# A change to a kernel

A Trainium2 kernel in raw Bass. Each change is traced through the code before it is run; then its result is given, and at the end why.

## The inputs

From the reference program:

~~~python
D_MODEL = 2048
BATCH = 1
SEQ = 256
DEPTH = 1
CHUNK = 64
Q_BLOCK = 128
FOX_HEADS = 8
FOX_HEAD_DIM = 128
DIFF_HEADS = 8
DIFF_QK_DIM = 64
DIFF_HEAD_DIM = 2 * DIFF_QK_DIM
ROPE_DIM = DIFF_QK_DIM // 4
ROPE_THETA = 500000.0
D_FF = 5504
CONV_WIDTH = 3
EPS = 1e-6
NEG_INF = -1e30
FOX_W = FOX_HEADS * FOX_HEAD_DIM
DIFF_W = DIFF_HEADS * DIFF_HEAD_DIM
MIX_W = FOX_W + DIFF_W
IN_COLS = 3 * FOX_W + FOX_HEADS + 3 * DIFF_W
kernel_name = "hybrid_fox_diffattn_convffn"
_drawn_inputs = setup_inputs
def setup_inputs(seed: int = 0) -> dict:
    key = jax.random.key(seed)
    ks = jax.random.split(key, 20)
    f32 = jnp.float32
    nrm = lambda k, shape, s: jax.random.normal(k, shape, f32) * s
    gain = lambda k, shape: 1.0 + 0.02 * jax.random.normal(k, shape, f32)
    return {
        "x": jax.random.normal(ks[0], (BATCH, SEQ, D_MODEL), f32),
        "norm1_g": gain(ks[1], (DEPTH, D_MODEL)),
        "w_in": nrm(ks[2], (DEPTH, D_MODEL, IN_COLS), D_MODEL ** -0.5),
        "b_forget": 3.0 + 0.5 * jax.random.normal(ks[3], (DEPTH, FOX_HEADS), f32),
        "fox_q_g": gain(ks[4], (DEPTH, FOX_HEAD_DIM)),
        "fox_k_g": gain(ks[5], (DEPTH, FOX_HEAD_DIM)),
        "diff_q_g": gain(ks[6], (DEPTH, DIFF_QK_DIM)),
        "diff_k_g": gain(ks[7], (DEPTH, DIFF_QK_DIM)),
        "lam_q1": nrm(ks[8], (DEPTH, DIFF_QK_DIM), 0.1),
        "lam_k1": nrm(ks[9], (DEPTH, DIFF_QK_DIM), 0.1),
        "lam_q2": nrm(ks[10], (DEPTH, DIFF_QK_DIM), 0.1),
        "lam_k2": nrm(ks[11], (DEPTH, DIFF_QK_DIM), 0.1),
        "diff_subln_g": gain(ks[12], (DEPTH, DIFF_HEAD_DIM)),
        "w_out": nrm(ks[13], (DEPTH, MIX_W, D_MODEL), MIX_W ** -0.5),
        "norm2_g": gain(ks[14], (DEPTH, D_MODEL)),
        "w_up": nrm(ks[15], (DEPTH, D_MODEL, 2 * D_FF), D_MODEL ** -0.5),
        "conv_w": nrm(ks[16], (DEPTH, CONV_WIDTH, 2 * D_FF), CONV_WIDTH ** -0.5),
        "conv_b": nrm(ks[17], (DEPTH, 2 * D_FF), 0.02),
        "w_down": nrm(ks[18], (DEPTH, D_FF, D_MODEL), D_FF ** -0.5),
    }
def setup_inputs(seed=0):
    import zlib
    import numpy as np
    out = dict(_drawn_inputs(seed))
    spreads = {}
    factors = {'norm1_g': 2.754,
     'fox_q_g': 8.0,
     'fox_k_g': 8.0,
     'diff_q_g': 4.749,
     'diff_k_g': 5.14,
     'lam_k1': 8.0,
     'lam_q2': 8.0,
     'diff_subln_g': 5.8,
     'norm2_g': 4.179,
     'conv_b': 4.385}
    for name, (base, spread) in spreads.items():
        noise = np.random.default_rng([zlib.crc32(name.encode()), seed]).standard_normal(out[name].shape)
        drawn = base * np.exp(spread * noise) if base else spread * noise
        out[name] = __import__('jax').numpy.asarray(drawn.astype(out[name].dtype))
    for name, factor in factors.items():
        out[name] = (out[name] * factor).astype(out[name].dtype)
    return out
~~~

## The kernel

This version passes the check below. Parts that the changes do not touch are left out, as marked.

~~~python
from contextlib import ExitStack
import numpy as np
import concourse.bass as bass
from concourse import mybir
F32 = mybir.dt.float32
F32R = mybir.dt.float32r
ALU = mybir.AluOpType
ACT = mybir.ActivationFunctionType
AX_X = mybir.AxisListType.X
P = 128
S, D, F = 256, 2048, 5504
H = 8
# ... lines 13 to 72 left out
def hybrid_layer_kernel(nc, xT_d, xtok_d, w0_d, win_d, wrest_d, const_d, row_d, vec_d, out_d):
# ... lines 74 to 76 left out
    with ExitStack() as ctx:
# ... lines 78 to 82 left out
        raw = sb("raw", RING * PW)
# ... lines 84 to 196 left out
        t_added, t_hi, t_lo, t_used = sem("t_added"), sem("t_hi"), sem("t_lo"), sem("t_used")
        s_added, s_hi, s_lo = sem("s_added"), sem("s_hi"), sem("s_lo")
# ... lines 199 to 237 left out
        def x1_block(o, m, blk, at=0, n=BLOCK):
# ... lines 239 to 248 left out
        def fresh(d):
            return d - FT not in KEPT
        def a_order():
            return [d for o in range(2) for d in SEVEN[o] if fresh(d)]
        def a_count(d):
            return a_order().index(d if fresh(d) else d - FT)
# ... lines 255 to 402 left out
        def _(pe):
# ... lines 404 to 622 left out
            def seven_pieces(d, o):
# ... lines 624 to 648 left out
                pe.wait_ge(s_lo, a_count(d) + 1)
                product(own[0][1], a_sum(3), b(1, 1))
                pe.wait_ge(t_lo, 2 * n + 1)
                product(shared_bank(o, 2), a_sum(0), b_sum(0), first, last)
                product(shared_bank(o, 3), a_sum(2), b_sum(1), first, last)
                pe.wait_ge(t_lo, 2 * n + 2)
# ... lines 655 to 687 left out
        def _(act):
# ... lines 689 to 1079 left out
            def down_split(s):
                d = s + 4
                split_hi(DOWN0 + d, d % RING, (DOWN0 + d) // RING + 1, PW if seven(d) is None else BLOCK)
                act_hi(d, d % FT, d % RING)
                if seven(d - 1) is not None:
                    if fresh(d - 1):
# ... lines 1086 to 1096 left out
        def _(dve):
# ... lines 1098 to 1133 left out
            def norm_apply(f, p, kind, v=None):
                n = 4 if kind == "fox" else 8
                w = 2 * M * HD // n
                v = p if v is None else v
# ... lines 1138 to 1253 left out
            def before_split(f, kind, b, at, trail=False, p_blocks=False):
                if b == at["scores"]:
                    row_maxima(f, kind)
                if b == at["scores"] + 1:
                    normalise(f, kind)
                    if p_blocks and at is not BLOCK_AT:
# ... lines 1260 to 1317 left out
            def frame(f, p, kind, next_kind, at=None, trail=False, last=False, forget=False, turn=False, spill=False,
                      p_blocks=True):
                for b in range(8):
# ... lines 1321 to 1323 left out
                    if b == 7:
                        norm_stats(f + 1, next_kind)
                        if p_blocks and at is BLOCK_AT:
# ... lines 1327 to 1470 left out
                dve.transpose(utT[:, at], ut[:, at]).then_inc(u_turned, 1)
            def conv_taps(pb, t, gate, par, tiles):
                i, c = pb * BATCH + t, 0 if gate else 4
                y, y1, n = conv_half(y1_t, t % 2, gate), conv_half(y2_t, t % 2, gate), t if gate else tiles + t
                dve.wait_ge(g_y2 if gate else v_y2, i + 1)
                dve.scalar_tensor_tensor(out=y1, in0=pre_conv(par, n, 1), scalar=tile(conv, i, 1, 8, c + 1),
                                         in1=y1, op0=ALU.mult, op1=ALU.add).then_inc(g_y1 if gate else v_y1, 1)
                dve.wait_ge(g_y1 if gate else v_y1, i + 1)
                if gate and not (isinstance(i, int) and i < 2):
                    dve.wait_ge(g_silu, i - 1)
                dve.scalar_tensor_tensor(out=y, in0=pre_conv(par, n, 0), scalar=tile(conv, i, 1, 8, c),
                                         in1=y1, op0=ALU.mult, op1=ALU.add).then_inc(g_y if gate else v_y, 1)
            def gate_times_value(pb, t):
                i = pb * BATCH + t
                dve.wait_ge(v_y, i + 1)
                dve.wait_ge(g_silu, i + 1)
                dve.tensor_tensor(tile(a_all, i), silu_t[:, t % 2 * S:(t % 2 + 1) * S], conv_half(y1_t, t % 2, False),
                                  ALU.mult).then_inc(a_done, 1)
            def up_steps(pb, s, par, tiles=BATCH):
                if s in (1, 2):
                    turn_up(pb, s - 1, tiles * P)
                if s >= 10:
                    conv_taps(pb, (s - 10) // 2, s % 2 == 0, par, tiles)
                if s in (13, 14):
                    gate_times_value(pb, s - 13)
            def late_steps(pb, s, par):
                if s in (0, 3):
                    conv_taps(pb, 3, s == 0, par, BATCH)
                if s in (4, 5):
                    gate_times_value(pb, s - 2)
            def tail_steps(f):
                if f in (9, 10):
                    turn_up(FULL, f - 9, LW)
                for j in range(3):
                    if f - j in CONV_TAIL:
                        pb, t, tiles = CONV_TAIL[f - j]
                        if j < 2:
                            conv_taps(pb, t, j == 0, pb % 2, tiles)
                        else:
                            gate_times_value(pb, t)
            def act_lo(d, kt, s):
                dve.wait_ge(a_hi, d + 1)
                ast = a_s[:, s * 2 * S:(s + 1) * 2 * S]
                dve.tensor_tensor(part(ast, 1), by_half(tile(a_all, kt)), part(f32(ast), 0), ALU.subtract).then_inc(a_lo, 1)
            def up_batch(nb, par, post=True, spill=True, ahead=UW, last=False):
                for s in range(KT):
                    if not post and s == 1:
                        x1_add(OUT_BLOCKS - 1)
                    split_lo(nb * KT + (UP0 + s + 4), s % RING, 2 * (ahead if s >= 12 else LW if last else UW))
                    if not post and s < 9:
                        x1_steps(OUT_BLOCKS - 2 + (s > 0), (s + 7) % 8)
                    if last and s >= 12:
                        act_lo(s - 12, s - 12, s % RING)
                    if spill:
                        late_steps(nb - 2, s, par)
                    if last and s in (1, 2):
                        turn_up(FULL - 1, s - 1, UW)
                    elif post and not last:
                        up_steps(nb - 1, s, 1 - par)
                    if not post and s == 8:
                        pads = uT[:].rearrange("p (n q) -> p n q", q=UB)[:, :, 0:2]
                        dve.wait_ge(piece_used, UP0)
                        dve.memset(pads, 0.0).then_inc(pad_set, 1)
                    if not post and s == 13:
                        dve.wait_ge(x1sq_done, M * OUT_BLOCKS)
                        dve.tensor_reduce(r2n[:], x1sum[:].rearrange("p (b m) -> p m b", m=M), AX_X, ALU.add).then_inc(x1sum_done, 1)
                        dve.wait_ge(x1sum_done, 1)
                        dve.tensor_scalar(r2_ms[:], r2n[:], 1.0 / D, EPS, ALU.mult, ALU.add).then_inc(r2_in, 1)
                        newton(r2[:], r2_ms[:], r2g[:], r2n[:], r2_guess, 1, r2_sq, r2_half, r2_ready)
            dve.wait_ge(conv_landed, 16)
            up_batch(0, 0, post=False, spill=False)
            dve.wait_ge(pad_set, 1)
            up_batch(1, 1, spill=False)
            up_batch(2, 0)
            with dve.Fori(1, 4) as i:
                up_batch(i * 2 + 1, 1)
                up_batch(i * 2 + 2, 0)
            up_batch(FULL - 1, 1, ahead=LW)
            up_batch(FULL, 0, last=True)
            def a_sums(d):
                n, kt = a_count(d), d % FT
                dve.wait_ge(a_done, kt + 2)
                dve.wait_ge(s_hi, n)
                if n == 0:
                    dve.wait_ge(piece_used, DOWN0)
                dve.tensor_tensor(s_raw(0), down_a(kt, 1), down_a(kt + 1, 1), ALU.add).then_inc(s_added, 1)
                dve.tensor_tensor(s_raw(2), down_a(kt, 0), down_a(kt, 1), ALU.subtract).then_inc(s_added, 1)
                dve.wait_ge(s_added, 4 * n + 1)
                dve.tensor_tensor(s_raw(1), s_raw(0), down_a(kt, 0), ALU.subtract).then_inc(s_added, 1)
            def a_last_sum(d):
                n, kt = a_count(d), d % FT
                dve.wait_ge(s_added, 4 * n + 3)
                dve.tensor_tensor(s_raw(3), down_a(kt + 1, 0), s_raw(1), ALU.subtract).then_inc(s_added, 1)
            def first_sums(d):
                n, s = seven(d), d % RING
                for k in range(2):
                    dve.wait_ge(raw_landed[s + k], ((DOWN0 + d) // RING + 1 - AHEAD // RING) * 16)
                dve.wait_ge(t_hi, 2 * n)
                right = raw[:, s * PW:(s + 2) * PW].rearrange("p (k c) -> p k c", k=2)[:, :, BLOCK:PW]
                left = slot(raw, s).rearrange("p (b c) -> p b c", b=2)
                dve.tensor_tensor(t_raw(0, 2).rearrange("p (b c) -> p b c", b=2), right, left, ALU.subtract).then_inc(t_added, 1)
            def second_sum(d):
                n, s = seven(d), d % RING
                dve.wait_ge(t_added, 3 * n + 1)
                dve.tensor_tensor(t_raw(2), slot(raw, s + 1, BLOCK, BLOCK), t_raw(0), ALU.subtract).then_inc(t_added, 1)
            def third_sum(d):
                n, s = seven(d), d % RING
                dve.wait_ge(t_added, 3 * n + 2)
                dve.tensor_tensor(t_raw(3), slot(raw, s + 1, BLOCK), t_raw(2), ALU.subtract).then_inc(t_added, 1)
            def sums_lo(n, first):
                dve.wait_ge(t_hi, 2 * n + (1 if first else 2))
                c = 0 if first else 2 * BLOCK
                dve.tensor_tensor(sums_lo_t[:, c:c + 2 * BLOCK], t_raw(c // BLOCK, 2),
                                  f32(sums_hi_t[:, c:c + 2 * BLOCK]), ALU.subtract).then_inc(t_lo, 1)
            def a_sums_lo(d):
                dve.wait_ge(s_hi, a_count(d) + 1)
                dve.tensor_tensor(a_sum_low(d), s_raw(0, 4), f32(a_sum_high(d)),
                                  ALU.subtract).then_inc(s_lo, 1)
            def down_split(s):
                d = s + 4
                before, at, behind, trail = [seven(c) for c in (d + 1, d, d - 1, d - 2)]
                if trail is not None:
# ... lines 1593 to 1598 stand in the diff
                    third_sum(d)
                if behind is not None:
# ... lines 1601 to 1611 stand in the diff
                m6, m5, m7 = [bank(shared_bank(o, i)) for i in (1, 2, 3)]
                if step == 0:
                    dve.wait_ge(m1_taken, 1 + count // 3)
                    dve.tensor_tensor(t_raw(1), m6, t_raw(0), ALU.add).then_inc(m_added, 1)
                    dve.tensor_tensor(x1[0][0], x1[0][0], t_raw(0), ALU.add).then_inc(x1_seven, 1)
                if step == 1:
                    dve.wait_ge(m_added, count + 1)
                    dve.tensor_tensor(t_raw(2), m5, t_raw(1), ALU.add).then_inc(m_added, 1)
                    dve.tensor_tensor(t_raw(3), m7, t_raw(1), ALU.add).then_inc(m_added, 1)
                if step == 2:
                    dve.wait_ge(m_added, count + 2)
                    dve.tensor_tensor(x1[0][1], x1[0][1], t_raw(2), ALU.add).then_inc(x1_seven, 1)
                    dve.tensor_tensor(x1[1][1], x1[1][1], t_raw(2), ALU.add).then_inc(x1_seven, 1)
                if step == 3:
                    dve.wait_ge(m_added, count + 3)
                    dve.tensor_tensor(x1[1][0], x1[1][0], t_raw(3), ALU.add).then_inc(x1_seven, 1)
                    dve.wait_ge(x1_seven, done + 3)
                    dve.tensor_tensor(x1[1][1], m7, x1[1][1], ALU.add).then_inc(x1_seven, 1)
            def add_x1(o, blocks):
                if SEVEN[o]:
                    dve.wait_ge(x1_seven, 5 * (o and bool(SEVEN[0])) + 5)
                for n, (m, blk) in blocks:
                    if n < 3 + o:
                        dve.wait_ge(tile_summed, 3 * o + n + 1)
                    else:
                        dve.wait_ge(piece_used, DOWN0 + FT)
                    x1 = x1_block(o, m, blk)
                    dve.tensor_tensor(x1, bank(down_bank(o, m, blk)), x1, ALU.add).then_inc(o_done, 1)
                if o == 1:
                    dve.wait_ge(piece_used, ALL_PIECES)
                    dve.wait_ge(o_done, 8)
                    x1 = x1_block(o, *BLOCKS[3], HALF, HALF)
                    dve.tensor_tensor(x1, bank(down_bank(0, 0, 0), 0, HALF), x1, ALU.add).then_inc(o_done, 1)
            numbered = list(enumerate(BLOCKS))
            for s in range(DOWN_PIECES - 4):
                down_split(s)
                if s < 40:
                    tail_steps(s)
                if ADD_AT <= s < ADD_AT + 2:
                    add_x1(0, numbered[2 * (s - ADD_AT):2 * (s - ADD_AT) + 2])
                for o in range(2):
                    if SEVEN[o] and 0 <= s - SEVEN[o][-1] - 3 < 4:
                        add_seven(o, s - SEVEN[o][-1] - 3)
            for s in range(DOWN_PIECES - 4, SEVEN[1][-1] + 7):
                add_seven(1, s - SEVEN[1][-1] - 3)
            add_x1(1, numbered)
        @block.gpsimd
        def _(pool):
            def gain_tables():
                for m in range(M):
                    at = m * TW // M
                    table = trig[:, at:at + TW // M].rearrange("p (n a d) -> p n a d", n=4, a=2)
                    angles = const[:, C_TRIG + m * 4 * ROPE_HALF:C_TRIG + (m + 1) * 4 * ROPE_HALF]
                    angles = angles.rearrange("p (a d) -> p a d", a=2).unsqueeze(1).to_broadcast([P, 4, 2, 2 * ROPE_HALF])
                    gains = row[:, R_DG:R_BF].rearrange("p (n d) -> p n d", n=4)
                    last = pool.tensor_tensor(table, angles, gains.unsqueeze(2).to_broadcast([P, 4, 2, 2 * ROPE_HALF]),
                                              ALU.mult)
                last.then_inc(trig_ready, 1)
            def rotate(f, p):
                pool.wait_ge(normed, f)
                q4 = qn[:, p * 2 * M * HD:(p + 1) * 2 * M * HD].rearrange("p (n d) -> p n d", d=DQK)[:, :, 0:2 * ROPE_HALF]
                prod = rope[:, p * TW:(p + 1) * TW].rearrange("p (n a d) -> p n a d", n=8, a=2)
                table = trig[:].rearrange("p (n a d) -> p n a d", n=8, a=2)
                pool.tensor_tensor(prod, q4.unsqueeze(2).to_broadcast([P, 8, 2, 2 * ROPE_HALF]), table,
                                   ALU.mult).then_inc(rope_prod, 1)
                pool.wait_ge(rope_prod, f)
                pool.tensor_tensor(q4.rearrange("p n (a d) -> p n a d", a=2), prod[:, :, :, 0:ROPE_HALF],
                                   prod[:, :, :, ROPE_HALF:2 * ROPE_HALF], ALU.add).then_inc(rope_done, 1)
            pool.memset(const[:, C_DM + P:C_DM + 2 * P], 0.0)
            pool.memset(const[:, C_FM + P:C_FM + 2 * P], 0.0)
            pool.wait_ge(const_landed, 16)
            pool.tensor_copy(const[:, C_DM + 2 * P:C_DM + 3 * P], const[:, C_DM:C_DM + P]).then_inc(chunk_ready, 1)
            pool.wait_ge(gains_ready, 1)
            gain_tables()
            pool.wait_ge(trig_ready, 1)
            with pool.Fori(0, H // 2) as i:
                rotate(i * 2 + 1, 0)
                rotate(i * 2 + 2, 1)
            pool.wait_ge(fox_landed, 32)
            pool.tensor_copy(const[:, C_FM + 2 * P:C_FM + 3 * P], const[:, C_FM:C_FM + P])
# ... lines 1692 to 1752 left out
~~~

## The check

Each version is built for the chip and then run in the instruction-level simulator with its race detector on. The run must end, and the outputs must be finite and agree with the reference within bounds. A version can fail by a data race, a semaphore race, a deadlock, NaN or inf, wrong values, a read of memory that it has not written, or a refusal by the build. The simulator fills memory that was never written with NaN and refuses most reads of bytes that still belong to an earlier tile. The race detector takes semaphore waits and drains, with what follows from them, as order. Queue order serves between TensorE's matmuls and transposes, except in the row-tile case below; on another engine it does not order a compute instruction's write after an earlier compute instruction's read, whatever the distance. It also counts as data races, when nothing orders them, two engines on one PSUM bank and 32-partition quadrant, reads included; two matmuls from different row tiles of one tiling mode into one bank and quadrant; and two Pool instructions in which different Q7 cores both read or both write the same 16 partitions, the cores being counted from each operand's start partition. A wait on an engine's compute instruction covers its earlier compute instructions. Most reads of SBUF or PSUM bytes last written under another tensor's name are refused, padding included.

## Change 1, to the kernel above

~~~diff
--- before.py
+++ after.py
@@ -1593,6 +1593,7 @@
                     sums_lo(trail, False)
                 split_lo(DOWN0 + d, d % RING, PW if at is None else BLOCK)
                 if at is not None:
+                    first_sums(d)
                     second_sum(d)
                 act_lo(d, d % FT, d % RING)
                 if at is not None:
@@ -1601,11 +1602,9 @@
                     if fresh(d - 1):
                         a_sums_lo(d - 1)
                     sums_lo(behind, True)
-                if before is not None:
-                    if fresh(d + 1):
-                        a_sums(d + 1)
-                        a_last_sum(d + 1)
-                    first_sums(d + 1)
+                if before is not None and fresh(d + 1):
+                    a_sums(d + 1)
+                    a_last_sum(d + 1)
             def add_seven(o, step):
                 count, x1 = 3 * (o and bool(SEVEN[0])), [[x1_block(o, m, blk) for blk in range(2)] for m in range(M)]
                 done = 5 * (o and bool(SEVEN[0]))
~~~

### Trace

1. Hunk 1 adds `first_sums(d)` in DVE's `down_split`, between `split_lo(DOWN0 + d, d % RING, ...)` and `second_sum(d)`. It reads `raw` slots s and s+1, writes t_raw(0) and t_raw(1), waits on `raw_landed` and `t_hi`, and increments `t_added`. Hunk 2 removes `first_sums(d + 1)` from the end of the preceding step and keeps `a_sums(d + 1)` and `a_last_sum(d + 1)` under `before is not None and fresh(d + 1)`. No shape or index changes.

2. Does each seven piece still get exactly one call? Before, step d-1 called it for d when `seven(d)` was set, through `before`. Now step d calls it through `at`. The sets agree unless the first piece, d = 4, is a seven piece; the old form would never have served that one, so the passing code has none there. Calls match.

3. Does the `t_added` count hold? Each n adds three: first 3n+1, second 3n+2, third 3n+3. `second_sum` waits for 3n+1, now right after its producer, and `third_sum` for 3n+2. For n = 0 the values are 1, 2, 3; for n = 1 they are 4, 5, 6. The issue order is still first, second, third, so the explicit waits still cover the read after write through t_raw(0).

4. Can it hang? `first_sums(d)` waits for `t_hi` >= 2n, which comes from ACT's work on earlier groups. ACT's `down_split` for d begins with `split_hi` of piece d and `act_hi(d)`, and turns to `seven(d - 1)` only afterwards. So the `split_lo` now ahead of `first_sums(d)` needs only ACT's piece d, while ACT needs this group's `t_added` one step later. The landing wait for s+1 concerns piece d+1 and was met even earlier in the old order. No cycle is visible in the printed lines.

5. Is t_raw(0) or t_raw(1) overwritten too soon? With seven pieces two apart, step d-1 issues `sums_lo(behind, True)`, which reads t_raw(0, 2). Previously `first_sums` came at the end of that same step; now `sums_lo(trail, False)` and `split_lo` stand between, with their waits. The `t_hi` wait moves along with the write. `add_seven` also uses t_raw, and moving the write later does not bring it ahead of any former use. Nothing is lost here.

6. The kept `a_sums(d + 1)` and `a_last_sum(d + 1)` have their own waits: `a_done` >= kt + 2, `s_hi` >= n, `s_added` >= 4n+1 and 4n+3. None of them depends on `first_sums`. For n = 0, `a_sums` keeps its `piece_used` wait. That closes the A side.

7. What protects the raw bytes? `left = slot(raw, s)` reads both blocks of slot s, and `right` reads the second block of slots s and s+1. Raw is a ring: piece d + RING lands in slot d % RING again. In the old order the DVE reads of slot s were `first_sums(d)` at step d-1, then `split_lo(d)`. The reads of slot s+1 were `first_sums(d)`, `second_sum(d)` and `third_sum(d)`, all before `split_lo(d + 1)`. So `split_lo` of a piece was the last DVE reader of its slot, and a refill waiting for that increment covered the sums, since a wait on a compute instruction covers the engine's earlier compute instructions.

8. In the new order `first_sums(d)` reads slot s after `split_lo(d)` has incremented. Take s = d % RING: a refill with piece d + RING released by `split_lo(d)` may write slot s while `left` is being read. The `raw_landed` waits in `first_sums` are landing waits with ge, so a later landing satisfies them too; they do not hold off the writer. Queue position on DVE does not extend an earlier increment to a later read. Slot s+1 stays covered by `split_lo(d + 1)`.

9. The refill's own wait, and the body of `split_lo`, are left out, so a separate wait on `t_added` by the loader cannot be excluded. The printed lines show no order of the new read before the refill.

10. Operands are unchanged: the same SBUF subtraction on DVE, no PSUM, no new name. The build has nothing new to refuse.

11. Weighing: counts, `t_added` order and progress hold. The one exposed place is the read of raw slot s moved past the slot's `split_lo`, formerly its last reader. The forecast is a data race between `first_sums(d)` and the DMA refill of that slot, with the unseen loader wait as the remaining doubt. Wrong values from overwritten weights would come second.

Verdict before the run: it fails with a data race (chance of passing: 27 in 100).

### Result

The version failed with a data race.

~~~text
RaceCondition: Single-core race (core 0)
WRITE(raw) without proper synchronization with prior op READ(raw) which is DVE instruction #1058, but this WRITE is only synchronized with DVE instructions through #1057. The current op is SDMA packets on HWDGE queue of SP (qSPDynamicHW) engines 0,1,2,3,4,5,6,7,8,9,10,11,12,13,14,15 (#480 on engine 0).
Prior Instruction I-10522 : DVE TensorTensor wait:S[t_hi]>=0 out=[dt.float32@sums_t_set:[[2048, 128], [1, 1024]]] in=[dt.float32@raw_set+2560:[[4096, 128], [1024, 2], [1, 512]], dt.float32@raw_set+2048:[[4096, 128], [1, 1024]]] op=AluOpType.subtract  update:S[t_added]++1
Current Instruction I-702 :  SP DMACopy out=[dt.float32@raw_set+2048:[[4096, 128], [1, 1024]], R64[SP_bcreg0_lo:SP_bcreg0_hi]] in=[dt.float32@in_wrest_set:R[SP_tmp_700][[1024, 128], [1, 1024]], R64[SP_bcreg0_lo:SP_bcreg0_hi]] queue=qSPDynamicHW mode=Copy oob_is_err=True cce_op=AluOpType.bypass single_packet=False ant_dge_precooked=True  update:S[raw_landed2]+=16
~~~

## Trying a fix

Step 8 found it: #1058 is `first_sums(d)` with n = 0 (`t_hi` >= 0), reading slot 2 at offset 2048, while the SP refill for `raw_landed2` is ordered only through #1057, likely `split_lo(d)`. The sums must issue before that increment; slot s+1 already has this order.

~~~diff
--- before.py
+++ after.py
@@ -1592,7 +1592,8 @@
                 if trail is not None:
                     sums_lo(trail, False)
+                if at is not None:
+                    first_sums(d)
                 split_lo(DOWN0 + d, d % RING, PW if at is None else BLOCK)
                 if at is not None:
-                    first_sums(d)
                     second_sum(d)
                 act_lo(d, d % FT, d % RING)
~~~

`split_lo(d)` is again the last DVE reader of slot s, so a refill that waits for its increment also covers `first_sums(d)`, which still runs in its own step. `t_added` keeps its order. The `t_hi` wait for 2n precedes `split_lo(d)` as it did in the passing code, and no wait is added. A hidden conflict on t_raw remains possible, but every DVE wait that used to precede the write still does. A pass is likely. Chance of passing: 91 in 100.

The patched version passed the check.

The run confirms that issuing `first_sums(d)` before `split_lo(...)` orders its read before the refill; the patched version was not run on a chip. The fault is cured with no wait added. Given up is only the change's place after `split_lo`: piece d's split again stands behind the landing of piece d+1. The call stays in step d. That #1057 is `split_lo(d)` was a guess at left-out lines, marked as likely. No other printed place needs mending.

## Why change 1 failed

The deciding rule is the check's: a wait on an engine's compute instruction covers its earlier compute instructions, never later ones. Before the change, `first_sums(d + 1)` ran in the preceding `down_split`, ahead of that piece's `split_lo`, and that order protected the read.

A chip would be exposed too. The Trainium skill's overview says engines run in parallel and synchronize only through semaphores, so the refill may replace weights while the sums read them. How often it would strike was not measured.

The trace in hindsight. The forecast was right. Steps 7 and 8 decided it, and they hold. Steps 7 and 4 rested on left-out lines: 7 took the refill to wait on `split_lo`'s increment, and 4 judged progress with ACT's lines partly missing. The pass of the patched version agrees with both. Step 5's "two apart" was an assumption, since `SEVEN` is not printed. The result settles the doubt of step 9: no wait on `t_added` orders the loader behind this read. The counts of step 3, 1 to 3 for n = 0 and 4 to 6 for n = 1, recount correctly. Wrong values, named second, are not shown by either run.

To carry over. When a read of a ring slot is moved on its engine, check that it still precedes the instruction whose increment releases that slot to the refilling DMA, or that another wait orders the refill behind the read. Behind the instruction that releases the slot, waits that a later landing also satisfies do not hold off the refill.
